# A change to a kernel

A Trainium2 kernel in raw Bass. Each change is traced through the code before it is run; then its result is given, and at the end why.

## The inputs

From the reference program:

~~~python
D_MODEL = 1024
BATCH = 1
SEQ = 1024
DEPTH = 1
DEC_BATCH = 8
DEC_SEQ = 8
PAST_LEN = 1024
PAGE_SIZE = 128
N_HEADS = 8
HEAD_DIM = 64
V_DIM = 2 * HEAD_DIM
QK_WIDTH = N_HEADS * 2 * HEAD_DIM
ATTN_WIDTH = N_HEADS * V_DIM
POOL_WINDOWS = (2, 4, 8, 16)
N_POOL_GROUPS = len(POOL_WINDOWS)
POOL_WIDTH = 1024
POOL_GROUP = POOL_WIDTH // N_POOL_GROUPS
POOL_BUF = max(POOL_WINDOWS) - 1
D_FF = 2816
CONV_W = 3
FFN_BUF = CONV_W - 1
Q_BLOCK = 128
EPS = 1e-6
NEG = -1e30
IN_WIDTH = 2 * QK_WIDTH + ATTN_WIDTH + POOL_WIDTH + 2 * D_MODEL
SPLITS = (QK_WIDTH, 2 * QK_WIDTH, 2 * QK_WIDTH + ATTN_WIDTH,
          2 * QK_WIDTH + ATTN_WIDTH + POOL_WIDTH,
          2 * QK_WIDTH + ATTN_WIDTH + POOL_WIDTH + D_MODEL)
kernel_name = "diffattn_pool_gated_hybrid_step"
~~~

The reference program's inputs, by name, type and shape:

~~~text
x_prompt: float32 [1, 1024, 1024]
x_sample: float32 [8, 8, 1024]
cache_k: float32 [1, 80, 128, 8, 128]
cache_v: float32 [1, 80, 128, 8, 128]
state_pool: float32 [1, 8, 15, 1024]
state_ffn_conv: float32 [1, 8, 2, 5632]
page_table: int32 [8, 8]
norm_mix: float32 [1, 1024]
w_in: float32 [1, 1024, 6144]
q_norm: float32 [1, 2, 64]
k_norm: float32 [1, 2, 64]
lambda_q1: float32 [1, 64]
lambda_k1: float32 [1, 64]
lambda_q2: float32 [1, 64]
lambda_k2: float32 [1, 64]
head_norm: float32 [1, 8, 128]
w_pool: float32 [1, 4, 256, 256]
pool_scale: float32 [1, 4, 256]
w_attn_branch: float32 [1, 1024, 1024]
w_pool_branch: float32 [1, 1024, 1024]
w_out: float32 [1, 1024, 1024]
norm_ffn: float32 [1, 1024]
w_up: float32 [1, 1024, 5632]
conv_w: float32 [1, 3, 5632]
conv_b: float32 [1, 5632]
w_down: float32 [1, 2816, 1024]
~~~

## The kernel

This version passes the check below. Parts that the changes do not touch are left out, as marked.

~~~python
from contextlib import ExitStack
import concourse.bass as bass
from concourse import mybir
F32 = mybir.dt.float32
F32R = mybir.dt.float32r
I32 = mybir.dt.int32
ALU = mybir.AluOpType
ACT = mybir.ActivationFunctionType
AX = mybir.AxisListType
P = 128
EPS = 1e-6
NEG = -1e30
# ... lines 13 to 19 left out
):
    D = x_prompt.shape[2]
    KT = D // P
    SEQ = x_prompt.shape[1]
    NB, NS = x_sample.shape[0], x_sample.shape[1]
    NSAMP = NB * NS
    TOK = SEQ + NSAMP
    QT = SEQ // P
    TT = QT + 1
    NH, VD = cache_k.shape[3], cache_k.shape[4]
    HD = VD // 2
    PAGE = cache_k.shape[2]
    NPG = page_table.shape[1]
# ... lines 33 to 43 left out
    def rows(t):
        return P if t < QT else NSAMP
# ... lines 46 to 74 left out
    ident = const("ident", [P, P])
# ... lines 76 to 78 left out
    qT_s = const("qT_s", [P, NH, NSAMP])
    kT_s = const("kT_s", [P, NH + 1, NSAMP])
# ... lines 81 to 87 left out
    row_max = const("row_max", [P, 2, 2])
# ... lines 89 to 105 left out
    raw = [r(f"raw{i}", [P, TT, 3 * VD]) for i in range(2)]
    qT = [r(f"qT{i}", [P, SEQ]) for i in range(2)]
    kT = [r(f"kT{i}", [P, SEQ]) for i in range(2)]
    e_at = r.at
    E = [r(f"E{i}", [P, 2, SEQ]) for i in range(2)]
    pt_at = r.at
    PTs = [r(f"PTs{i}", [P, 4 * P]) for i in range(2)]
    osb_at = r.at
    osb = r("osb", [P, QT // 2, VD])
    sq = r("sq", [P, 3, 2 * VD])
    PAIRS = KT - 1
    both = r("both", [P, PAIRS, 2 * NSAMP], F32R)
# ... lines 118 to 126 left out
    with ctx:
        PS = ctx.enter_context(nc.psum_tensor("PS", [P, 8, 512], F32))
        scores_ps = PS[:, 0:4, :].rearrange("p (c b) n -> p c (b n)", c=2)
        PJ, B_PT, B_O = 4, 6, 7
        def sem(name):
            return ctx.enter_context(nc.semaphore(name))
# ... lines 133 to 152 left out
        pj_full = sem("pj_full")
        pj_free = sem("pj_free")
        lower_copied = sem("lower_copied")
        sumsq_qk = sem("sumsq_qk")
# ... lines 157 to 164 stand in the diff
        p_ready = sem("p_ready")
        pt_full = sem("pt_full")
        pt_free = sem("pt_free")
        kv_st = [sem(f"kv_st{i}") for i in range(2)]
        o_st = [sem(f"o_st{i}") for i in range(2)]
        class Step:
            def __init__(self, eng, s):
                self.eng, self.s, self.n = eng, s, 0
            def __call__(self, ins):
                self.n = self.n + 1
                ins.then_inc(self.s, 1)
# ... lines 176 to 197 stand in the diff
                bank = 2 * (t % 2) + half
                if t >= 2:
                    e.wait_ge(lo_x, 2 * (t - 2) + half + 1)
                for j in range(4):
                    kt = 4 * half + j
                    ins = e.transpose(PS[:, bank, j * P:j * P + rows(t)],
                                      xt[t % 3][0:rows(t), kt * P:(kt + 1) * P],
                                      ident[0:rows(t), 0:rows(t)])
                ins.then_inc(tr_x, 1)
        def pe_project(e, n, slot, s, between, first=False):
            if s == 0 and not first:
                e.wait_ge(w_tail, n * 3 + 3)
            e.wait_ge(pj_free, n * TT + s + 1)
            bank = PJ + (slot + s) % 2
            for i in range(KT):
                kt = i
                if s == QT:
                    kt = 0 if i == 0 else KT - 1 if i == 1 else i - 1
                if i in between:
                    between[i]()
                if first and kt in (0, 3, 6):
                    e.wait_ge(w_tail, kt // 3 + 1)
                h3 = w_hi[slot][:, kt, :, :].rearrange("p a b -> p (a b)")
                l3 = w_lo[slot][:, kt, :, :].rearrange("p a b -> p (a b)")
                if s == QT and kt < PAIRS:
                    out = PS[:, bank, 0:3 * VD]
                    e.matmul(out, both[:, kt, :], h3, start=kt == 0, stop=False)
                    ins = e.matmul(out, both[:, kt, :], l3, start=False, stop=kt == PAIRS - 1)
                    continue
                a_hi = act_hi[:, kt, s * P:s * P + rows(s)]
                a_lo = act_lo[:, kt, s * P:s * P + rows(s)]
                out = PS[0:rows(s), bank, 0:3 * VD]
                e.matmul(out, a_hi, h3, start=kt == 0, stop=False)
# ... lines 231 to 326 stand in the diff
            for s in range(TT):
                if s + 1 < TT:
                    pe_norm_transposes(e, s + 1)
# ... lines 330 to 336 stand in the diff
            pe_head(e, NH - 2, 0, True)
            pe_head(e, NH - 1, 1, False)
        SPLITS = [(0, 3), (3, 6), (6, KT)]
        def act_split_w(e, m, slot, piece):
            a, b = SPLITS[piece]
            if isinstance(m, int) and m == 0:
                e.wait_ge(w0_ld[piece], 48)
            elif piece == 0:
                e.wait_ge(w_ld, m * 48)
            e.activation(w_hi[slot][:, a:b, :, :], w_raw[:, a:b, :, :], ACT.Copy).then_inc(w_head, 1)
        def act_evac_projection(e, n, slot, s, stored):
            if s == 0:
                e.wait_ge(kv_st[slot], stored * 64 + 1)
                e.wait_ge(pj_free, n * TT + 2)
# ... lines 351 to 425 stand in the diff
                         accum_out=sst[0:rows(t), t % 4, 0:1]).then_inc(sumsq_x, 1)
        def act_phase1(e):
            e.wait_ge(sst_set, 1)
            for t in range(3):
# ... lines 430 to 432 left out
                act_split_w(e, 0, 0, t)
            for t in range(TT):
                for half in range(2):
                    e.wait_ge(tr_x, 2 * t + half + 1)
                    if t == QT:
                        k0, k1 = 4 * half, min(4 * half + 4, PAIRS)
                        e.activation(both[:, k0:k1, 0:NSAMP], PS[:, 2 * (t % 2) + half, 0:(k1 - k0) * P]
                                     .rearrange("p (a b) -> p a b", b=P)[:, :, 0:NSAMP], ACT.Copy)
                    e.activation(act_hi[:, 4 * half:4 * half + 4, t * P:t * P + rows(t)],
                                 PS[:, 2 * (t % 2) + half, :].rearrange("p (a b) -> p a b", b=P)[:, :, 0:rows(t)],
                                 ACT.Copy).then_inc(hi_x, 1)
                if t + 3 < TT:
                    e.wait_ge(sumsq_x, t + 3)
                    act_sumsq_x(e, t + 3)
                if t >= 1:
                    act_evac_projection(e, 0, 0, t - 1, 0)
# ... lines 449 to 457 stand in the diff
                for slot in range(2):
                    act_head(e, i * 2 + slot, slot, True, True, i + slot)
            act_head(e, NH - 2, 0, True, False, NH // 2 - 1)
            act_head(e, NH - 1, 1, False, False, 0)
        def dve_normalize_x(e, t):
            e.wait_ge(rstd_x, t + 1)
            e.scalar_tensor_tensor(out=xt[t % 3][0:rows(t), :], in0=xt[t % 3][0:rows(t), :],
                                   scalar=rst[0:rows(t), t % 4, 0:1], in1=gain_x[0:rows(t), :],
                                   op0=ALU.mult, op1=ALU.mult).then_inc(xn_x, 1)
        def dve_tail_x(e, t):
            for half in range(2):
                e.wait_ge(hi_x, 2 * t + half + 1)
                src = PS[:, 2 * (t % 2) + half, :].rearrange("p (a b) -> p a b", b=P)[:, :, 0:rows(t)]
# ... lines 471 to 474 left out
                e.tensor_tensor(act_lo[:, 4 * half:4 * half + 4, t * P:t * P + rows(t)], src,
                                act_hi[:, 4 * half:4 * half + 4, t * P:t * P + rows(t)].bitcast(F32),
                                ALU.subtract).then_inc(lo_x, 1)
        def dve_add_upper(e, n, slot):
            e.wait_ge(lower_copied, n + 1)
            dst = raw[slot][0:NSAMP, QT, :]
            e.tensor_tensor(dst, dst, PS[NSAMP:2 * NSAMP, PJ + (slot + QT) % 2, 0:3 * VD], ALU.add).then_inc(pj_free, 1)
        def dve_sumsq_qk(e, step, n, slot, g):
            e.wait_ge(pj_free, n * TT + 3 * g + 3 + 2)
            src = raw[slot][:, 3 * g:3 * g + 3, 0:2 * VD]
            step(e.tensor_tensor(sq[:, :, :], src, src, ALU.mult))
            e.tensor_reduce(ss[:, 0:12].rearrange("p (t c) -> p t c", t=3),
                            sq[:, :, :].rearrange("p t (c d) -> p t c d", d=HD), AX.X, ALU.add).then_inc(sumsq_qk, 1)
        def dve_scale_qk(e, n, slot, g):
            e.wait_ge(rstd_qk, n * 3 + g + 1)
            src = raw[slot][:, 3 * g:3 * g + 3, 0:2 * VD].rearrange("p t (c d) -> p t c d", d=HD)
            e.tensor_tensor(src, src, rs[:, 0:12].rearrange("p (t c) -> p t c", t=3).unsqueeze(3)
# ... lines 492 to 501 stand in the diff
            n = (s + 1) * P
            b = s % 2
            step(e.reciprocal(rden[:, b, :], den[:, b, :]))
            e.tensor_scalar(E[b][:, 0, 0:n], E[b][:, 0, 0:n], rden[:, b, 0:1], None, ALU.mult)
            step(e.tensor_scalar(rden[:, b, 1:2], rden[:, b, 1:2], neglam[:, 0:1], None, ALU.mult))
            e.scalar_tensor_tensor(out=E[b][:, 0, 0:n], in0=E[b][:, 1, 0:n], scalar=rden[:, b, 1:2],
                                   in1=E[b][:, 0, 0:n], op0=ALU.mult, op1=ALU.add).then_inc(p_ready, 1)
        def dve_head(e, step, h, slot, proj):
            for s in range(TT):
# ... lines 511 to 518 left out
                if proj and s in (3, 6):
                    dve_sumsq_qk(e, step, h + 1, 1 - slot, s // 3 - 1)
                if proj and s in (4, 7):
                    dve_scale_qk(e, h + 1, 1 - slot, s // 3 - 1)
                if proj and s == QT:
                    dve_add_upper(e, h + 1, 1 - slot)
        DVE_HEAD = 4 * QT + 3
        def dve_phase1(e, step):
            e.memset(sst[:, :, :], 1.0).then_inc(sst_set, 1)
            for slot in range(2):
                step(e.memset(raw[slot][NSAMP:P, QT, :], 0.0))
# ... lines 530 to 544 left out
            e.tensor_reduce(lam_s[:, 0:2], lam_v[:, 0:2, :], AX.X, ALU.add).then_inc(lam_step, 1)
# ... lines 546 to 566 left out
        def pool_rstd(e, step, dst, src, width, n):
            step(e.tensor_tensor(dst, src, inv_n[n][:, 0:width], ALU.mult))
            step(e.tensor_tensor(dst, dst, eps_t[0:dst.shape[0], 0:width], ALU.add))
            return e.tensor_tensor(dst, dst, neghalf[0:dst.shape[0], 0:width], ALU.pow)
# ... lines 571 to 573 left out
        def pool_gain_qk(e, n, slot, g):
            e.wait_ge(scaled_qk, n * 3 + g + 1)
            part = raw[slot][:, 3 * g:3 * g + 3, 0:2 * VD]
            e.tensor_tensor(part, part, gain_qk[:, :].unsqueeze(1).to_broadcast([P, 3, 2 * VD]),
                            ALU.mult).then_inc(gained_qk, 1)
        def pool_split_w(e, m, slot, piece):
            a, b = SPLITS[piece]
            e.wait_ge(w_head, m * 3 + piece + 1)
            e.tensor_tensor(w_lo[slot][:, a:b, :, :], w_raw[:, a:b, :, :],
                            w_hi[slot][:, a:b, :, :].bitcast(F32), ALU.subtract).then_inc(w_tail, 1)
        def pool_head(e, step, h, slot, proj, split):
# ... lines 585 to 604 stand in the diff
            step(e.memset(eps_t[:, :], EPS))
            for n, tile in inv_n.items():
                step(e.memset(tile[:, :], 1.0 / n))
            e.affine_select(out=ident[:, :], in_=ident[:, :], compare_op=ALU.not_equal, fill=1.0, base=0,
                            pattern=[[-1, P]], channel_multiplier=1).then_inc(consts, 1)
            e.sem_inc(pj_free, 2)
            for s in (fm_free, fm_full):
                e.sem_inc(s, 2 + N_U)
            for s in (kv_st[0], kv_st[1], o_st[1], os_st[0], os_st[1], st_st, os_full, os_copied, pt_free,
                      exp_done, pts_copied):
# ... lines 615 to 618 left out
            step(e.memset(kT_s[:, NH, :], 0.0))
# ... lines 620 to 627 left out
        def pool_phase1(e, step):
            for t in range(TT):
                e.wait_ge(sumsq_x, t + 1)
                pool_rstd(e, step, rst[:, t % 4, 0:1], sst[:, t % 4, 0:1], 1, D).then_inc(rstd_x, 1)
                if t < 3:
                    pool_split_w(e, 0, 0, t)
# ... lines 634 to 638 left out
            pool_split_w(e, 1, 1, 0)
# ... lines 640 to 656 left out
        def sp_load_w(e, m):
            for x in range(3):
                e.dma_start(w_raw[:, :, x, :], w_in_v[:, :, bass.ds(m * VD + x * D, VD)]).then_inc(w_ld, 16)
        def sp_store_kv(e, h, slot):
            e.wait_ge(gained_qk, h * 3 + 3)
            for dst_p, dst_s, x in ((k_prompt, k_sample, 1), (v_prompt, v_sample, 2)):
                e.dma_start(dst_p[0, 0][:, bass.ds(h, 1), :].rearrange("(t p) a d -> p t (a d)", p=P),
                            raw[slot][:, 0:QT, x * VD:(x + 1) * VD]).then_inc(kv_st[slot], 16)
                e.dma_start(dst_s[0][:, :, bass.ds(h, 1), :].rearrange("b q a d -> (b q) (a d)"),
                            raw[slot][0:NSAMP, QT, x * VD:(x + 1) * VD]).then_inc(kv_st[slot], 16)
        def sp_load_x(e, t):
# ... lines 668 to 670 left out
            e.dma_start(xt[t % 3][0:rows(t), :], src).then_inc(x_ld[t % 3], 16)
# ... lines 672 to 711 left out
        HG = NH // 2
# ... lines 713 to 751 left out
        N_FP = 6
# ... lines 753 to 755 left out
        V_LAG = 11
        STEPS = NB * NPG + V_LAG
        places = [1, 3, 5] + [b * NPG + j for b in range(1, NB) for j in (0, 2, 4, 6)] + [NB * NPG, NB * NPG + 2]
# ... lines 759 to 763 left out
        def pe_chunk(e, p, between):
            n, c = divmod(p, NC)
            use = NH * TT + p
            if c == 0:
                e.wait_ge(fw_tail, n + 1)
            e.wait_ge(pj_free, use + 1)
            c0, cw = CHUNKS[c]
            for kt in range(KT):
                if kt in between:
                    between[kt]()
                for w, x, first, last in ((fw_hi, act_hi, True, False), (fw_hi, act_lo, False, False), (fw_lo, act_hi, False, True)):
                    ins = e.matmul(PS[:, PJ + use % 2, 0:cw], w[n % 2][:, kt, :], x[:, kt, c0:c0 + cw],
                                   start=first and kt == 0, stop=last and kt == KT - 1)
            ins.then_inc(pj_full, 1)
        def act_chunk(e, p):
            n, c = divmod(p, NC)
            use = NH * TT + p
            c0, cw = CHUNKS[c]
            if p == 0:
                e.wait_ge(pj_free, use + 2)
            if c == 0 and n > N_FP:
                act_spill(e, n - 1)
            if c == 0 and n >= N_FP + 2:
                e.wait_ge(ga_st[(n - N_FP) % 2], 16 * ((n - N_FP) // 2))
            e.wait_ge(pj_full, use + 1)
            dst = sig_p[:, n, c0:c0 + cw] if n < N_FP else ga_ring[(n - N_FP) % 2][:, c0:c0 + cw]
            e.activation(dst, PS[:, PJ + use % 2, 0:cw], ACT.Copy).then_inc(pj_free, 1)
            if c == NC - 1 and n + 2 <= N_U:
                fm_head(e, n + 2, n % 2)
        def act_spill(e, n):
            m = n - N_FP
            e.wait_ge(pj_free, 2 + NH * TT + NC * (n + 1))
            e.dma_start(ga_dram[:, m, :], ga_ring[m % 2][:, :]).then_inc(ga_st[m % 2], 16)
        def pool_chunk(e, p):
            n, c = divmod(p, NC)
            if c == NC - 1 and n + 2 <= N_U:
                fm_tail(e, n + 2, n % 2)
                e.wait_ge(fw_tail, n + 3)
        def sp_chunk(e, p):
            n, c = divmod(p, NC)
# ... lines 804 to 810 stand in the diff
                e.wait_ge(kv_st[i], NH // 2 * 64 + 1)
        def pe_key_page(e, b, j):
            g = b * NPG + j
            e.wait_ge(k_ld[g % RK], 16 * (g // RK + 1))
            for odd in range(2):
                idx = 2 * j + odd
                e.wait_ge(kt_copied, b * KT_PER + idx - 1 if idx else b * KT_PER)
                for q in range(HG):
                    h = 2 * q + odd
                    ins = e.transpose(PS[:, B_KT + odd, q * PAGE:(q + 1) * PAGE], k_pg[g % RK][:, h * VD:(h + 1) * VD], ident[:, :])
# ... lines 821 to 835 left out
        def pe_new_scores(e, b):
            for odd in range(2):
                for q in range(HG):
                    h = 2 * q + odd
                    ins = e.matmul(PS[4 * NS * q:4 * NS * (q + 1), B_NEW, 0:NSAMP], queries(b, h), kT_s[:, h, :],
                                   start=odd == 0, stop=odd == 1)
            ins.then_inc(sc_new, 1)
        def pe_probs(e, b):
            e.wait_ge(pick_done, b + 1)
            for j in range(NPG):
                ins = e.matmul(PS[:, B_PTS, j * NH * NS:(j + 1) * NH * NS], es[b % 2][:, j * PAGE:(j + 1) * PAGE],
                               pick_r[b % 2][:, :], start=True, stop=True)
# ... lines 848 to 854 stand in the diff
            if j == 0:
                e.wait_ge(pts_copied, 2 * b + 3)
            g = b * NPG + j
# ... lines 858 to 871 left out
        def pages_at(step):
            keys = divmod(step, NPG) if step < NB * NPG else None
            scores = divmod(step - 1, NPG) if 1 <= step <= NB * NPG else None
            values = divmod(step - V_LAG, NPG) if step >= V_LAG else None
            return keys, scores, values
        def pe_phase2(e):
            for step in range(STEPS):
                keys, scores, values = pages_at(step)
# ... lines 880 to 883 left out
                if values:
                    pe_value_page(e, *values)
                    if values[1] == NPG - 1:
                        pe_value_page(e, values[0], NPG)
# ... lines 888 to 896 left out
        def act_key_page(e, b, j):
            for odd in range(2):
# ... lines 899 to 902 left out
                e.activation(ktp[idx % 4][:, :], PS[:, B_KT + odd, :], ACT.Copy).then_inc(kt_copied, 1)
# ... lines 904 to 910 left out
        def act_take_values(e, b):
            e.wait_ge(os_st[b % 2], b // 2 * (16 * NH) + 1)
            e.wait_ge(os_full, b + 2)
            e.activation(os_sb[b % 2][:, :], PS[:, B_OS, 0:2 * VD], ACT.Copy).then_inc(os_copied, 1)
        def act_phase2(e):
            e.wait_ge(o_st[0], NH * 16)
            e.wait_ge(o_st[1], NH * 16 + 1)
            for step in range(STEPS):
                keys, scores, values = pages_at(step)
# ... lines 920 to 925 left out
                if values and values[0] >= 1 and values[1] < 4:
                    if values[1] == 0:
                        e.wait_ge(os_copied, values[0] + 1)
# ... lines 929 to 936 left out
        def dve_keys(e, step, b):
# ... lines 938 to 946 left out
            step(e.tensor_reduce(smax[:, par, 1:2], s_new[:, par, :], AX.X, ALU.max))
# ... lines 948 to 970 left out
        def pool_queries(e, step, b):
# ... lines 972 to 974 left out
            for c in range(2):
                dst = q_blk[b % 2][:, :].rearrange("p (g r x) -> p g r x", g=HG, r=2)
                src = qT_s[:, :, :].rearrange("p (g r) t -> p g r t", g=HG)
                ins = e.tensor_copy(dst[c * HD:(c + 1) * HD, :, :, c * NS:(c + 1) * NS],
                                    src[c * HD:(c + 1) * HD, :, :, b * NS:(b + 1) * NS])
                if c == 0:
                    step(ins)
# ... lines 982 to 992 stand in the diff
                pool_chunk(e, p)
            for s in range(STEPS):
                b, j = divmod(s, NPG)
# ... lines 996 to 999 left out
        def sp_load_page(e, g, ring, sems, cache):
            page = e.value_load(pgt[0:1, g:g + 1], min_val=0, max_val=NPHYS - 1)
            e.dma_start(ring[g % len(ring)][:, :], cache[0, bass.ds(page, 1)].rearrange("a p h d -> (a p) (h d)")
# ... lines 1003 to 1013 left out
        def after_first(j):
            return not (isinstance(j, int) and j == 0)
        def sp_phase2(e):
            e.wait_ge(pg_ld, 16)
            e.wait_ge(pj_full, NH * TT)
# ... lines 1019 to 1025 stand in the diff
            for p in range(TT):
                sp_chunk(e, p)
            phase1_over(e)
            for g in range(RV):
# ... lines 1030 to 1131 left out
        def fm_head(e, n, slot, kts=KT):
            e.wait_ge(fw_ld, weights(n) * 16 + 16)
            if isinstance(n, int) and n < N_FILL + 2:
                if n >= 2:
                    e.wait_ge(pj_full, NH * TT + NC * (n - 1))
            elif isinstance(n, int) and n == N_PB:
                fm_done(e, N_PL + KT // 2 - 1)
            else:
                fm_done(e, n - 2)
            e.activation(fw_hi[slot][:, 0:kts, :], fw_raw[:, 0:kts, :], ACT.Copy).then_inc(fw_head, 1)
        def fm_tail(e, n, slot, kts=KT):
            e.wait_ge(fw_head, weights(n) + 1)
            e.tensor_tensor(fw_lo[slot][:, 0:kts, :], fw_raw[:, 0:kts, :],
                            fw_hi[slot][:, 0:kts, :].bitcast(F32), ALU.subtract).then_inc(fw_tail, 1)
        def pe_fm_tile(e, n, slot, hi, lo, ready=None):
# ... lines 1147 to 1195 left out
        def pe_phase3(e):
            e.wait_ge(prep_ld, PREP_LOADS * 16)
            e.wait_ge(os_copied, NB + 1)
            e.wait_ge(pj_free, 2 + NH * TT + NC * N_FILL)
# ... lines 1200 to 1208 left out
            def u_rows_transpose(m):
# ... lines 1210 to 1212 left out
                e.transpose(PS[0:NSAMP + BUF, 7, 0:P], u_col[m % 2][:, :], ident[:, :]).then_inc(ur_full, 1)
            def prefix_transpose(m):
                if m:
                    e.wait_ge(pre_copied, m)
                e.transpose(PS[:, 6, 0:NB * BUF], sp_rows[:, m * P:(m + 1) * P],
                            ident[0:NB * BUF, 0:NB * BUF]).then_inc(pre_full, 1)
# ... lines 1219 to 1248 left out
        def act_phase3(e):
            phase2_over(e)
            e.wait_ge(prep_full, 1)
            for m in range(KT):
# ... lines 1253 to 1263 left out
                e.activation(samples[:, :, 0:BUF], PS[:, 6, 0:NB * BUF].rearrange("p (b x) -> p b x", b=NB),
                             ACT.Copy).then_inc(pre_copied, 1)
# ... lines 1266 to 1268 left out
                e.activation(ext[:, BUF + 2 * CW:BUF + SEQ], PS[:, b + 2, 0:SEQ - 2 * CW], ACT.Copy).then_inc(u_ready, 1)
                e.activation(samples[:, :, BUF:BUF + NS],
                             PS[:, b + 2, SEQ - 2 * CW:TOK - 2 * CW].rearrange("p (b x) -> p b x", b=NB),
                             ACT.Copy).then_inc(fm_free, 1)
# ... lines 1273 to 1287 left out
            def d_parts(kts):
                for kt in kts:
                    e.activation(act_hi[:, kt, :], dT[:, kt, :], ACT.Copy).then_inc(d_head, 1)
# ... lines 1291 to 1301 left out
            def o_part(idx, n_rows, c0):
                e.wait_ge(ot_done, idx * 2 + 2)
                e.activation(act_hi[:, :, bass.ds(c0, n_rows)], o_tmp[:, :, 0:n_rows], ACT.Copy).then_inc(o_head, 1)
# ... lines 1305 to 1309 left out
            def merged_head(n, m, slot, pair):
# ... lines 1311 to 1313 left out
                e.activation(flat(m_hi, m), sa_ring[slot][:, :], ACT.Copy).then_inc(m_head, 1)
# ... lines 1315 to 1327 left out
            e.activation(m_hi[:, KT - 1, :], sa_ring[1][:, :], ACT.Copy).then_inc(m_head, 1)
        def act_u_rows(e, m):
            e.wait_ge(ur_full, m + 1)
            e.activation(u_rows[:, m * P:(m + 1) * P], PS[0:NSAMP + BUF, 7, 0:P], ACT.Copy).then_inc(ur_copied, 1)
        def dve_pool_tile(e, step, m):
# ... lines 1333 to 1336 left out
            while sh < win:
                dst = u_sum[k % 2]
# ... lines 1339 to 1352 left out
        def dve_normalize_o(e, step, idx, n_rows=P):
# ... lines 1354 to 1362 left out
            e.tensor_tensor(v, v, rst[0:n_rows, 0, 0:NH].unsqueeze(2).to_broadcast([n_rows, NH, VD]), ALU.mult).then_inc(scaled_o, 1)
        def dve_take_o(e, idx, n_rows, c0):
# ... lines 1365 to 1370 left out
            e.tensor_tensor(act_lo[:, :, bass.ds(c0, n_rows)], o_tmp[:, :, 0:n_rows],
                            act_hi[:, :, bass.ds(c0, n_rows)].bitcast(F32), ALU.subtract).then_inc(o_tail, 1)
# ... lines 1373 to 1497 left out
        def sp_phase3(e):
# ... lines 1499 to 1515 left out
            with e.Fori(0, KT - 1) as i:
                e.wait_ge(o_tr, i * 2 + 2)
                e.dma_start(o_tile[:, :], o_dram[bass.ds(i * P, P), :]).then_inc(o_ld, 16)
# ... lines 1519 to 1528 left out
            def load_behind_merge(i, slot):
                e.wait_ge(m_sum, i + 1)
                e.dma_start(wo_raw[:, bass.ds(i, 1), :], w_out[0, bass.ds(i * P, P), :].unsqueeze(1)).then_inc(wo_ld, 16)
                e.wait_ge(m_tail, i + 1)
                e.dma_start(sa_ring[slot][:, :].unsqueeze(1), ga_dram[:, bass.ds(i + 2, 1), :]).then_inc(sa_ld[slot], 16)
# ... lines 1534 to 1595 left out
        def act_wo_head(e, kt):
# ... lines 1597 to 1599 left out
            e.activation(wo_hi[:, kt, :], wo_raw[:, kt, :], ACT.Copy).then_inc(wo_head, 1)
# ... lines 1601 to 1604 left out
        def act_phase4(e):
            for kt in range(2, KT):
                act_wo_head(e, kt)
            for t in range(TT + 1):
                if t < TT:
# ... lines 1610 to 1612 left out
                    e.activation(PS[0:rows(t), 4:6, :].rearrange("p a b -> p (a b)"), x1[0:rows(t), t, :], ACT.Square,
                                 accum_out=sst[0:rows(t), t % 4, 0:1]).then_inc(sumsq_h, 1)
                if t:
                    for half in range(2):
                        e.wait_ge(tr_h, 2 * (t - 1) + half + 1)
                        ps, hi, _ = h_half(t - 1, half)
                        e.activation(hi, ps, ACT.Copy).then_inc(hi_h, 1)
        def dve_phase4(e, step):
# ... lines 1621 to 1624 left out
            for t in range(TT):
# ... lines 1626 to 1629 left out
                e.tensor_tensor(v, v, PS[0:rows(t), 2 * (t % 2):2 * (t % 2) + 2, :], ALU.add).then_inc(x1_done, 1)
# ... lines 1631 to 1633 left out
                e.scalar_tensor_tensor(out=xn[0:rows(t), :], in0=x1[0:rows(t), t, :], scalar=rst[0:rows(t), t % 4, 0:1],
                                       in1=gain_h[0:rows(t), :], op0=ALU.mult, op1=ALU.mult).then_inc(xn_h, 1)
# ... lines 1636 to 1645 left out
        def sp_phase4(e):
            e.wait_ge(m_tail, KT)
            for t in range(TT):
                e.wait_ge(wo_tail, min(t, KT - 1) + 1)
                src = x_prompt[0, t * P:(t + 1) * P, :] if t < QT else x_sample.rearrange("b q d -> (b q) d")
                e.dma_start(x1[0:rows(t), t, :], src).then_inc(x1_ld, 16)
# ... lines 1652 to 1667 left out
        DOWN_USES = 2 * TT + 1
# ... lines 1669 to 1706 left out
        def pe_down(e, j, par):
            e.wait_ge(st_copied, 4 * j + 4)
            waited = False
            for u, (what, t, half) in enumerate(down_uses(j)):
                use = j * DOWN_USES + u
                e.wait_ge(dn_free, use + 1)
                bank = 6 + (par + u) % 2
# ... lines 1714 to 1749 left out
        def act_f_head(e, j, par, k):
# ... lines 1751 to 1753 left out
            e.activation(f_hi[i][:, SEQ:TOK].rearrange("p (b x) -> p b x", b=NB), samples(f_c[1], slice(0, NS)),
                         ACT.Copy).then_inc(f_head, 1)
        def act_phase5(e):
            e.wait_ge(f_zeros, 1)
            def unit(j, par, end):
                for q in range(4):
# ... lines 1760 to 1770 left out
                    if q >= 2 and not end:
# ... lines 1772 to 1774 left out
                        e.activation(wd_hi[k][:, :], wd_raw[:, :], ACT.Copy).then_inc(wd_head, 1)
# ... lines 1776 to 1781 left out
                    e.activation(samples(ext, slice(2, 2 + NS)),
                                 PS[:, b + 2, SEQ - 2 * CW:TOK - 2 * CW].rearrange("p (b x) -> p b x", b=NB),
                                 ACT.Copy).then_inc(fm_free, 1)
                    a = (q % 2) * FT + 2 * j + q // 2
                    pre = ffn_pre[:, :, :, :].rearrange("p a b c -> p (a b) c")[:, bass.ds(a, 1), :]
                    e.activation(samples(ext, slice(0, 2)), pre.rearrange("p a (b r) -> p (a b) r", b=NB),
                                 ACT.Copy).then_inc(ext_ready, 1)
                    if end and q == 3:
                        act_wd_last(e, j, 0)
            def act_wd_last(e, j, k):
                e.wait_ge(wd_ld, (2 * j + k) * 16 + 16)
                fm_done(e, N_UP + 4 * j + 2 + k)
                e.activation(wd_last[k][0], wd_raw[:, :], ACT.Copy).then_inc(wd_head, 1)
# ... lines 1795 to 1800 left out
            e.activation(y_part[0:NSAMP, :], x1[NSAMP:P, QT, :], ACT.Copy).then_inc(y_upper, 1)
        def dve_conv(e, step, j, par, q, between=lambda: None):
            x = 4 * j + q
            e.wait_ge(ext_ready, x + 1)
            dst = st_col[par][:, 2 * (q % 2) + q // 2, :]
# ... lines 1806 to 1817 left out
        def dve_product(e, j, par, k, between=lambda: None):
# ... lines 1819 to 1828 left out
        def dve_down(e, j, par, first=0, end=None):
            for u, (what, t, half) in list(enumerate(down_uses(j)))[first:end]:
                e.wait_ge(dn_full, j * DOWN_USES + u + 1)
                bank = 6 + (par + u) % 2
# ... lines 1833 to 1880 left out
        def sp_wait_states(e, j):
            e.wait_ge(dn_free, j * DOWN_USES + (7 if isinstance(j, int) and j == UNITS - 1 else 2 + DOWN_USES))
# ... lines 1883 to 1888 left out
        def sp_load_down(e, kt):
            if after_first(kt):
                e.wait_ge(wd_tail, kt)
            e.dma_start(wd_raw[:, :], w_down[0, bass.ds(kt * P, P), :]).then_inc(wd_ld, 16)
        def sp_phase5(e):
# ... lines 1894 to 1910 left out
            for t in range(TT):
# ... lines 1912 to 1915 left out
                dst = y_prompt[0, t * P:(t + 1) * P, :] if t < QT else y_sample.rearrange("b q d -> (b q) d")
                e.dma_start(dst, x1[0:rows(t), t, :]).then_inc(y_st, 16)
# ... lines 1918 to 1987 left out
~~~

## The check

Each version is built for the chip and then run in the instruction-level simulator with its race detector on. The run must end, and the outputs must be finite and agree with the reference within bounds. A version can fail by a data race, a semaphore race, a deadlock, NaN or inf, wrong values, a read of memory that it has not written, or a refusal by the build. The simulator fills memory that was never written with NaN and refuses most reads of bytes that still belong to an earlier tile. The race detector takes semaphore waits and drains, with what follows from them, as order. Queue order serves between TensorE's matmuls and transposes, except in the row-tile case below; on another engine it does not order a compute instruction's write after an earlier compute instruction's read, whatever the distance. It also counts as data races, when nothing orders them, two engines on one PSUM bank and 32-partition quadrant, reads included; two matmuls from different row tiles of one tiling mode into one bank and quadrant; and two Pool instructions in which different Q7 cores both read or both write the same 16 partitions, the cores being counted from each operand's start partition. A wait on an engine's compute instruction covers its earlier compute instructions. Most reads of SBUF or PSUM bytes last written under another tensor's name are refused, padding included.

## Change 1, to the kernel above

~~~diff
--- before.py
+++ after.py
@@ -157,8 +157,10 @@
         rstd_qk = sem("rstd_qk")
         scaled_qk = sem("scaled_qk")
         gained_qk = sem("gained_qk")
-        b7_full = sem("b7_full")
-        b7_free = sem("b7_free")
+        qk_full = sem("qk_full")
+        qk_free = sem("qk_free")
+        o_full = sem("o_full")
+        o_free = sem("o_free")
         s_full = sem("s_full")
         negm_ready = sem("negm_ready")
         exp_done = sem("exp_done")
@@ -176,22 +178,15 @@
                 self.eng.wait_ge(self.s, self.n)
             def loop(self, i, per):
                 self.n = self.n + i * per
-        def bank_uses(proj):
-            order, n = {}, 0
-            for s in range(TT):
-                if s == 2 or (proj and s in (5, 8)):
-                    order["q", s], order["k", s] = n, n + 1
-                    n += 2
-                if s >= 1:
-                    order["o", s] = n
-                    n += 1
-            return order, n
-        USES, USES_PER = bank_uses(True)
-        LAST_USES, LAST_USES_PER = bank_uses(False)
-        FIRST_USES = 4
+        QK_FIRST, QK_PER = 4, 6
         PT_AT = [0, 1, 2, 3, 4, 6, 8, 10, 12]
-        def b_use(h, proj, key):
-            return FIRST_USES + h * USES_PER + (USES if proj else LAST_USES)[key]
+        O_AT = 3 * P
+        def qk_part(h, slot, proj, place):
+            for n, sl, g, places in ((h, slot, 2, (3, 4)), (h + 1, 1 - slot, 0, (5, 6)), (h + 1, 1 - slot, 1, (8, 9))):
+                if place in places and (g == 2 or proj):
+                    part = places.index(place)
+                    return n, sl, g, part, QK_FIRST + h * QK_PER + 2 * ((g + 1) % 3) + part
+            return None
         def pe_norm_transposes(e, t):
             e.wait_ge(xn_x, t + 1)
             for half in range(2):
@@ -231,96 +226,95 @@
                 e.matmul(out, a_hi, l3, start=False, stop=False)
                 ins = e.matmul(out, a_lo, h3, start=False, stop=s < QT and kt == KT - 1)
             ins.then_inc(pj_full, 1)
-        def pe_qk_transposes(e, n, slot, g, use, parts=(0, 1)):
-            for part in parts:
-                if part == 0:
-                    e.wait_ge(gained_qk, n * 3 + g + 1)
-                e.wait_ge(b7_free, use + part)
-                for j in range(3):
-                    t = 3 * g + j
-                    ins = e.transpose(PS[:, B_O, j * P:j * P + rows(t)],
-                                      raw[slot][0:rows(t), t, part * VD:(part + 1) * VD],
-                                      ident[0:rows(t), 0:rows(t)])
-                ins.then_inc(b7_full, 1)
-        def qk_group(h, slot, proj, s):
-            if s == 2:
-                return h, slot, 2, b_use(h, proj, ("q", 2))
-            if proj and s in (5, 8):
-                return h + 1, 1 - slot, s // 3 - 1, b_use(h, proj, ("q", s))
-            return None
+        def pe_qk_transposes(e, n, slot, g, part, use, values):
+            if part == 0:
+                e.wait_ge(gained_qk, n * 3 + g + 1)
+            e.wait_ge(qk_free, use)
+            if not isinstance(values, int) or values:
+                e.wait_ge(o_free, values)
+            for j in range(3):
+                t = 3 * g + j
+                ins = e.transpose(PS[:, B_O, j * P:j * P + rows(t)],
+                                  raw[slot][0:rows(t), t, part * VD:(part + 1) * VD],
+                                  ident[0:rows(t), 0:rows(t)])
+            ins.then_inc(qk_full, 1)
+        def scores_of(s):
+            n = (s + 1) * P
+            if s < 2:
+                return PS[:, s, 0:2 * n].rearrange("p (c n) -> p c n", c=2)
+            return scores_ps[:, :, 0:n]
         def pe_scores(e, h, slot, s):
-            if s == 0:
-                e.wait_ge(b7_free, FIRST_USES - 1 + h * USES_PER)
-            e.wait_ge(exp_done, h * QT + s + 1)
+            if s % 3 == 0:
+                e.wait_ge(qk_free, QK_FIRST - 2 + h * QK_PER + 2 * (s // 3))
+            if s != 1:
+                e.wait_ge(exp_done, h * QT + s + 1)
             n = (s + 1) * P
             for c in range(2):
                 for b in range(0, n, 512):
                     w = min(512, n - b)
-                    ins = e.matmul(PS[:, 2 * c + b // 512, 0:w],
+                    ins = e.matmul(scores_of(s)[:, c, b:b + w],
                                    qT[slot][c * HD:(c + 1) * HD, s * P:(s + 1) * P],
                                    kT[slot][c * HD:(c + 1) * HD, b:b + w], start=True, stop=True)
             ins.then_inc(s_full, 1)
-        def pe_probs_transpose(e, h, s, g):
+        def probs_tail_bank(slot, s):
+            return 1 if s >= QT - 2 else PJ + (1 - slot + s) % 2
+        def pe_probs_transpose(e, h, slot, s, g):
             if g == 0:
                 e.wait_ge(p_ready, h * QT + s + 1)
-            use = h * PT_AT[QT] + PT_AT[s] + g
-            e.wait_ge(pt_free, use + 1)
+                e.wait_ge(pt_free, h * PT_AT[QT] + PT_AT[s] + 1)
+                bank = B_PT
+            elif s < QT - 2:
+                e.wait_ge(pj_free, (h + 1) * TT + s + 2 + 1)
+                bank = probs_tail_bank(slot, s)
+            else:
+                e.wait_ge(exp_done, h * QT + QT + 1)
+                bank = probs_tail_bank(slot, s)
             for j in range(min(4, s + 1 - 4 * g)):
                 kt = 4 * g + j
-                ins = e.transpose(PS[:, B_PT, j * P:(j + 1) * P],
+                ins = e.transpose(PS[:, bank, j * P:(j + 1) * P],
                                   E[s % 2][:, 0, kt * P:(kt + 1) * P], ident[:, :])
             ins.then_inc(pt_full, 1)
-        def pe_values(e, h, slot, s, use_o):
-            e.wait_ge(b7_free, use_o)
+        def pe_values(e, h, slot, proj, s):
+            e.wait_ge(o_free, h * QT + s)
+            places = [p for p in range(s + 3 if s < QT - 1 else QT + 2) if qk_part(h, slot, proj, p)]
+            if places:
+                e.wait_ge(qk_free, qk_part(h, slot, proj, places[-1])[-1] + 1)
             for kt in range(s + 1):
                 g = kt // 4
                 use = h * PT_AT[QT] + PT_AT[s] + g
                 if kt % 4 == 0:
                     e.wait_ge(pt_free, use + 2)
-                ins = e.matmul(PS[:, B_O, 0:VD], PTs[(PT_AT[s] + g) % 2][:, (kt % 4) * P:(kt % 4 + 1) * P],
+                ins = e.matmul(PS[:, B_O, O_AT:O_AT + VD], PTs[(PT_AT[s] + g) % 2][:, (kt % 4) * P:(kt % 4 + 1) * P],
                                raw[slot][:, kt, 2 * VD:3 * VD], start=kt == 0, stop=kt == s)
-            ins.then_inc(b7_full, 1)
+            ins.then_inc(o_full, 1)
         def pe_head(e, h, slot, proj):
-            for s in range(TT):
-                if s < QT:
-                    pe_scores(e, h, slot, s)
-                def first_group():
-                    if s >= 1:
-                        pe_probs_transpose(e, h, s - 1, 0)
-                def second_group():
-                    if s >= 5:
-                        pe_probs_transpose(e, h, s - 1, 1)
-                group = qk_group(h, slot, proj, s)
-                def q_part():
-                    if group:
-                        pe_qk_transposes(e, *group, parts=(0,))
-                def k_part():
-                    if group:
-                        pe_qk_transposes(e, *group, parts=(1,))
-                def matmuls(between):
-                    if proj:
-                        pe_project(e, h + 1, 1 - slot, s, between)
-                    else:
-                        pe_chunk(e, s, between)
-                def first_and_q():
-                    first_group()
-                    q_part()
-                def q_and_first():
-                    q_part()
-                    first_group()
-                def k_and_second():
-                    k_part()
-                    second_group()
-                if s == QT:
-                    matmuls({3: q_and_first, 5: k_and_second})
-                elif s < 5:
-                    matmuls({2: first_and_q, 5: k_part})
+            def project(s, between={}):
+                if proj:
+                    pe_project(e, h + 1, 1 - slot, s, between)
                 else:
-                    first_group()
-                    q_part()
-                    matmuls({2: second_group, 5: k_part})
-                if s >= 1:
-                    pe_values(e, h, slot, s - 1, b_use(h, proj, ("o", s)))
+                    pe_chunk(e, s, between)
+            def probs(s, place):
+                pe_probs_transpose(e, h, slot, s, 0)
+                if s >= 4:
+                    pe_probs_transpose(e, h, slot, s, 1)
+                part = qk_part(h, slot, proj, place)
+                if part:
+                    pe_qk_transposes(e, *part, h * QT + s)
+            def last_two():
+                pe_values(e, h, slot, proj, QT - 2)
+                probs(QT - 1, QT + 1)
+            for s in range(2):
+                pe_scores(e, h, slot, s)
+            for s in range(2):
+                project(s)
+            for s in range(2, QT):
+                probs(s - 2, s)
+                pe_scores(e, h, slot, s)
+                pe_values(e, h, slot, proj, s - 2)
+                project(s)
+            probs(QT - 2, QT)
+            project(QT, {4: last_two})
+            pe_values(e, h, slot, proj, QT - 1)
         def pe_phase1(e):
             e.wait_ge(consts, 1)
             pe_norm_transposes(e, 0)
@@ -330,7 +324,8 @@
                 e.wait_ge(lo_x, 2 * s + 2)
                 pe_project(e, 0, 0, s, {}, first=s == 0)
                 if s in (5, 8):
-                    pe_qk_transposes(e, 0, 0, s // 3 - 1, 2 * (s // 3 - 1))
+                    for part in range(2):
+                        pe_qk_transposes(e, 0, 0, s // 3 - 1, part, 2 * (s // 3 - 1) + part, 0)
             with e.Fori(0, NH // 2 - 1) as i:
                 for slot in range(2):
                     pe_head(e, i * 2 + slot, slot, True)
@@ -351,75 +346,70 @@
             e.wait_ge(pj_full, n * TT + s + 1)
             e.activation(raw[slot][0:rows(s), s, :], PS[0:rows(s), PJ + (slot + s) % 2, 0:3 * VD],
                          ACT.Copy).then_inc(lower_copied if s == QT else pj_free, 1)
-        def act_evac_qk(e, n, slot, g, use, parts=(0, 1)):
-            for part in parts:
-                dst, dst_s = ((qT, qT_s), (kT, kT_s))[part]
-                e.wait_ge(b7_full, use + part + 1)
-                w = 3 * P if g < 2 else 2 * P
-                if g < 2:
-                    e.activation(dst[slot][:, 3 * g * P:3 * g * P + w], PS[:, B_O, 0:w],
-                                 ACT.Copy).then_inc(b7_free, 1)
-                else:
-                    e.activation(dst_s[:, bass.ds(n, 1), :], PS[:, B_O, w:w + NSAMP].unsqueeze(1), ACT.Copy)
-                    e.activation(dst[slot][:, 3 * g * P:3 * g * P + w], PS[:, B_O, 0:w],
-                                 ACT.Copy).then_inc(b7_free, 1)
-        def act_evac_probs(e, h, s, g):
+        def act_evac_qk(e, n, slot, g, part, use):
+            dst, dst_s = ((qT, qT_s), (kT, kT_s))[part]
+            e.wait_ge(qk_full, use + 1)
+            w = 3 * P if g < 2 else 2 * P
+            if g == 2:
+                e.activation(dst_s[:, bass.ds(n, 1), :], PS[:, B_O, w:w + NSAMP].unsqueeze(1), ACT.Copy)
+            e.activation(dst[slot][:, 3 * g * P:3 * g * P + w], PS[:, B_O, 0:w],
+                         ACT.Copy).then_inc(qk_free, 1)
+        def act_evac_probs(e, h, slot, s, g):
             use = h * PT_AT[QT] + PT_AT[s] + g
             e.wait_ge(pt_full, use + 1)
             w = min(4, s + 1 - 4 * g) * P
-            e.activation(PTs[(PT_AT[s] + g) % 2][:, 0:w], PS[:, B_PT, 0:w], ACT.Copy).then_inc(pt_free, 1)
+            bank = probs_tail_bank(slot, s) if g else B_PT
+            e.activation(PTs[(PT_AT[s] + g) % 2][:, 0:w], PS[:, bank, 0:w], ACT.Copy).then_inc(pt_free, 1)
         def act_exp(e, h, s):
             e.wait_ge(negm_ready, h * QT + s + 1)
             n = (s + 1) * P
             for c in range(2):
-                ins = e.activation(E[s % 2][:, c, 0:n], scores_ps[:, c, 0:n], ACT.Exp,
+                ins = e.activation(E[s % 2][:, c, 0:n], scores_of(s)[:, c, :], ACT.Exp,
                                    bias=negm[:, s % 2, c:c + 1], scale=SCALE,
                                    accum_out=den[:, s % 2, c:c + 1])
             ins.then_inc(exp_done, 1)
         def act_head(e, h, slot, proj, split, stored):
-            for s in range(TT):
-                if split and s in (0, 3, 6):
-                    if s == 0:
-                        e.wait_ge(pj_full, h * TT + TT)
-                    act_split_w(e, h + 2, slot, s // 3)
-                elif proj and not split and s in (0, 3):
-                    if s == 0:
-                        e.wait_ge(pj_full, h * TT + TT)
-                    fm_head(e, s // 3, s // 3)
-                group = qk_group(h, slot, proj, s)
-                def take_matmuls():
-                    if proj:
-                        act_evac_projection(e, h + 1, 1 - slot, s, stored)
-                    else:
-                        act_chunk(e, s)
-                if group and s == QT:
-                    act_evac_qk(e, *group, parts=(0,))
-                if s >= 1:
-                    act_evac_probs(e, h, s - 1, 0)
-                if group and s < QT:
-                    act_evac_qk(e, *group, parts=(0,))
-                if group and s == QT:
-                    act_evac_qk(e, *group, parts=(1,))
-                if s >= 5:
-                    act_evac_probs(e, h, s - 1, 1)
-                if s < QT:
-                    act_exp(e, h, s)
-                if group and s < QT:
-                    act_evac_qk(e, *group, parts=(1,))
-                take_matmuls()
-                if s >= 1:
-                    use = b_use(h, proj, ("o", s))
-                    if s == 1:
-                        e.wait_ge(o_st[1], h * 16 + 1)
-                    if s == QT // 2 + 1:
-                        e.wait_ge(o_st[0], h * 16 + 16)
-                    e.wait_ge(b7_full, use + 1)
-                    e.activation(osb[:, (s - 1) % (QT // 2), :], PS[:, B_O, 0:VD], ACT.Copy).then_inc(b7_free, 1)
-                if s in (QT // 2, QT):
-                    half = s // (QT // 2) - 1
-                    e.wait_ge(b7_free, use + 1)
+            def probs(s, place):
+                act_evac_probs(e, h, slot, s, 0)
+                if s >= 4:
+                    act_evac_probs(e, h, slot, s, 1)
+                part = qk_part(h, slot, proj, place)
+                if part:
+                    act_evac_qk(e, *part)
+            def values(s):
+                if s == 0:
+                    e.wait_ge(o_st[1], h * 16 + 1)
+                if s == QT // 2:
+                    e.wait_ge(o_st[0], h * 16 + 16)
+                e.wait_ge(o_full, h * QT + s + 1)
+                e.activation(osb[:, s % (QT // 2), :], PS[:, B_O, O_AT:O_AT + VD], ACT.Copy).then_inc(o_free, 1)
+                if s % (QT // 2) == QT // 2 - 1:
+                    half = s // (QT // 2)
+                    e.wait_ge(o_free, h * QT + s + 1)
                     e.dma_start(o_dram[half * SEQ // 2:(half + 1) * SEQ // 2, bass.ds(h * VD, VD)]
                                 .rearrange("(t p) d -> p t d", p=P), osb[:, :, :]).then_inc(o_st[half], 16)
+            def take_matmuls(s):
+                if proj:
+                    act_evac_projection(e, h + 1, 1 - slot, s, stored)
+                else:
+                    act_chunk(e, s)
+            for s in range(QT):
+                if s >= 2:
+                    probs(s - 2, s)
+                    values(s - 2)
+                act_exp(e, h, s)
+                if s == 0 and proj:
+                    e.wait_ge(pj_full, h * TT + TT)
+                if split and s in (0, 1, 3):
+                    act_split_w(e, h + 2, slot, (0, 1, 3).index(s))
+                elif proj and not split and s in (0, 3):
+                    fm_head(e, s // 3, s // 3)
+                take_matmuls(s)
+            probs(QT - 2, QT)
+            values(QT - 2)
+            probs(QT - 1, QT + 1)
+            take_matmuls(QT)
+            values(QT - 1)
         def act_sumsq_x(e, t):
             e.wait_ge(x_ld[t % 3], 16 * (t // 3 + 1))
             e.activation(junk[0:rows(t), :], xt[t % 3][0:rows(t), :], ACT.Square,
@@ -449,9 +439,11 @@
                 if t >= 6:
                     act_split_w(e, 1, 1, t - 6)
                 if t == 6:
-                    act_evac_qk(e, 0, 0, 0, 0)
+                    for part in range(2):
+                        act_evac_qk(e, 0, 0, 0, part, part)
             act_evac_projection(e, 0, 0, TT - 1, 0)
-            act_evac_qk(e, 0, 0, 1, 2)
+            for part in range(2):
+                act_evac_qk(e, 0, 0, 1, part, 2 + part)
             e.wait_ge(lam_step, 1)
             e.activation(lam_s[:, 2:4], lam_s[:, 0:2], ACT.Exp).then_inc(lam_step, 1)
             with e.Fori(0, NH // 2 - 1) as i:
@@ -492,10 +484,9 @@
                             .to_broadcast([P, 3, 4, HD]), ALU.mult).then_inc(scaled_qk, 1)
         def dve_max(e, step, h, s):
             e.wait_ge(s_full, h * QT + s + 1)
-            n = (s + 1) * P
-            diag = scores_ps[:, :, s * P:n]
+            diag = scores_of(s)[:, :, s * P:(s + 1) * P]
             step(e.tensor_tensor(diag, diag, causal[:, :].unsqueeze(1).to_broadcast([P, 2, P]), ALU.add))
-            step(e.tensor_reduce(row_max[:, s % 2, :], scores_ps[:, :, 0:n], AX.X, ALU.max))
+            step(e.tensor_reduce(row_max[:, s % 2, :], scores_of(s), AX.X, ALU.max))
             e.tensor_scalar(negm[:, s % 2, :], row_max[:, s % 2, :], -SCALE, None, ALU.mult).then_inc(negm_ready, 1)
         def dve_probs(e, step, h, s):
             e.wait_ge(exp_done, h * QT + s + 2)
@@ -585,20 +576,16 @@
             for s in range(TT):
                 if s == 0:
                     pool_rstd_qk(e, step, h, 2)
-                    if split:
-                        pool_split_w(e, h + 2, slot, 0)
-                    elif proj:
-                        fm_tail(e, 0, 0)
+                if split and s in (0, 1, 3):
+                    pool_split_w(e, h + 2, slot, (0, 1, 3).index(s))
+                elif proj and not split and s in (0, 3):
+                    fm_tail(e, s // 3, s // 3)
                 if s == 1:
                     pool_gain_qk(e, h, slot, 2)
                 if proj and s in (4, 7):
                     pool_gain_qk(e, h + 1, 1 - slot, s // 3 - 1)
                 if proj and s in (3, 6):
                     pool_rstd_qk(e, step, h + 1, s // 3 - 1)
-                    if split:
-                        pool_split_w(e, h + 2, slot, s // 3)
-                    elif s == 3:
-                        fm_tail(e, 1, 1)
         def pool_constants(e, step):
             step(e.memset(ident[:, :], 0.0))
             step(e.memset(neghalf[:, :], -0.5))
@@ -804,7 +791,7 @@
             if c == 0 and n >= 1 and n + 2 <= N_U:
                 fm_load(e, n + 2, gate_cols(n + 2) if n + 2 < N_U else w_in_cols(COL_U))
         def phase1_over(e):
-            e.wait_ge(b7_free, b_use(NH - 1, False, ("o", TT - 1)) + 1)
+            e.wait_ge(o_free, NH * QT)
             e.wait_ge(o_st[0], NH * 16)
             e.wait_ge(o_st[1], NH * 16 + 1)
             for i in range(2):
@@ -848,7 +835,7 @@
             ins.then_inc(pts_full, 1)
             e.wait_ge(os_copied, b + 1)
             if b == 0:
-                e.wait_ge(b7_free, b_use(NH - 1, False, ("o", TT - 1)) + 1)
+                e.wait_ge(o_free, NH * QT)
             e.matmul(PS[:, B_OS, 2 * VD:2 * VD + NH * NS], es[b % 2][:, PASTK:PASTK + PAGE], pick_r[b % 2][:, :],
                      start=True, stop=True).then_inc(pts_full, 1)
         def pe_value_page(e, b, j):
@@ -982,11 +969,11 @@
             ins.then_inc(qb_ready, 1)
             e.wait_ge(qb_ready, b + 1)
         def pool_phase2(e, step):
-            e.wait_ge(b7_free, b_use(NH - 2, True, ("o", TT - 1)) + 1)
+            e.wait_ge(o_free, (NH - 1) * QT)
             e.wait_ge(kv_st[0], NH // 2 * 64 + 1)
             for par in range(2):
                 step(e.memset(q_blk[par][:, :], 0.0))
-            e.wait_ge(b7_free, b_use(NH - 1, False, ("k", 2)) + 1)
+            e.wait_ge(qk_free, QK_FIRST + (NH - 1) * QK_PER + 2)
             for b in range(2):
                 pool_queries(e, step, b)
             for p in range(TT):
@@ -1019,7 +1006,7 @@
             for g in range(2):
                 sp_load_keys(e, g)
             sp_store_kv(e, NH - 1, 1)
-            e.wait_ge(b7_free, b_use(NH - 2, True, ("o", TT - 1)) + 1)
+            e.wait_ge(o_free, (NH - 1) * QT)
             e.wait_ge(kv_st[0], NH // 2 * 64 + 1)
             for g in range(2, RK):
                 sp_load_keys(e, g)
~~~

### Trace

1. The diff in order.
 - Semaphores: `b7_full`/`b7_free` become `qk_full`, `qk_free`, `o_full`, `o_free`.
 - Counting: `bank_uses` and `b_use` go. `QK_FIRST, QK_PER = 4, 6`, `O_AT = 3 * P` and `qk_part` arrive.
 - PE: `pe_qk_transposes` does one part, in bank 7 columns 0:384. `scores_of` puts s = 0 in bank 0 and s = 1 in bank 1, and later s in banks 0 to 3. The probs tail goes to a PJ bank or bank 1. Values go to bank 7 columns 384:512. `pe_head` runs probs and values two steps behind the scores.
 - ACT: evacuations, exp and `act_head` follow the same order. Weight pieces move to s = 0, 1, 3.
 - DVE: `dve_max` reads `scores_of(s)`.
 - Pool: split pieces move likewise.
 - Phase edges: waits are renamed to `o_free`/`qk_free`.

2. Do the `qk_free` counts fit? Phase 1 has uses 0 to 3. Head h has `4 + 6h + 2*((g+1)%3) + part`, so g=2 gives 4 and 5, g=0 gives 6 and 7, g=1 gives 8 and 9 at h=0. Scores at s=0 wait for 6h+2: at h=0 this is 2 (g=0 of phase 1), at h=1 it is 8, past uses 6 and 7. At s=3 the wait is 6h+4 and at h=1 gives 10, past uses 8 and 9. At s=6 it is 6h+6, past uses 4+6h and 5+6h. Head 7 has only g=2, ending at count 48, and Pool waits for 4+42+2 = 48. The counts match the uses.

3. Can PE write bank 7 while ACT reads the other column range? The part at `probs(s, ...)` waits `o_free >= h*QT + s`; the earlier values of this head are 0 to s-1, so all are copied. `pe_values(s)` waits for `o_free >= h*QT+s` and for the last place up to s+2. For s=6 the range is 0 to 8, before place 9 is issued; for s=7 it is 0 to 9. At h=0, s=0 `places` is empty, while phase 1's use 3 may be unread. The call still runs `e.wait_ge(pt_free, use + 2)`. That increment is on ACT's copy of probs 0, issued after `act_evac_qk(e, 0, 0, 1, ...)`, and a wait on an engine's compute instruction covers its earlier compute instructions. Bank 7 is ordered.

4. Is the probs tail in a PJ bank safe? At loop 6, s=4, slot 0: bank `PJ + (1+4)%2` = 5. `pj_free >= (h+1)*9 + 7` with two initial increments means projections 0 to 4 are taken, the last one in bank 5 included. Project 6 reuses bank 5, but `pe_values(4)` before it waits `pt_free` for use 5, the copy out of that bank. In head 7 the chunk bank is `PJ + (72+p)%2`, equal to `PJ + (0+s)%2` at slot 1. For s = 6 and 7 the tail uses bank 1 after `exp_done >= h*8+9`, all eight exps with the initial one. The s=7 tail follows `pt_free >= h*12+11`, which covers use 9. Closed by those waits.

5. Does PTs get overwritten early? ACT's copy for row s waits a `pt_full` whose transpose follows `pe_values(s-1)` on PE. Use-2 belongs to row s-1 or earlier. At the end `last_two` runs values 6 before probs 7. E[s%2] is similar: exp(s) follows `act_evac_probs` of s-2, hence PE's transposes of it.

6. Does the skipped wait at s=1 leave bank 1 exposed? Scores 0 already waited for `exp_done >= h*8+1`, the whole previous head. The tail's last read of bank 1 is covered by `pe_values(7)` waiting `pt_free`. Between engines, bank 1 is clear.

7. Does each score pair keep its own bank? The old destination was `PS[:, 2 * c + b // 512, 0:w]`, so c=0 wrote bank 0 or 1 and c=1 bank 2 or 3. The new code for s=0 returns `PS[:, s, 0:2 * n].rearrange("p (c n) -> p c n", c=2)` with n=128: c=0 writes bank 0 columns 0:128 and c=1 bank 0 columns 128:256. At s=1, n=256: c=0 is bank 1 columns 0:256 and c=1 bank 1 columns 256:512. The bytes are disjoint and fit 512 columns.

8. Which array rows do the two matmuls use? The operands are `qT[slot][c * HD:(c + 1) * HD, ...]` and the same slice of kT. VD is 128, so HD is 64: c=0 reads partitions 0:64 and c=1 reads 64:128. These are the two row tiles of the 64-row mode. Each output covers M=128 partitions, thus all four quadrants of the bank. The Trainium skill's PSUM page states that two TensorE writes from different row tiles of one tiling mode into one bank and quadrant collide, raising error 1004 or giving wrong sums.

9. Does anything separate them? The body is `for c in range(2): for b in range(0, n, 512):` with one trip of b for n=128 or 256. No wait, drain or other instruction lies between the matmuls; the only `then_inc` follows the second. Queue order does not serve across row tiles in this check. Disjoint columns do not help, since the conflict is by bank and quadrant. It arises at head 0, s=0, on every schedule, and again at s=1. For s=2, n=384: c=0 is bank 0 and c=1 bank 2, still separate. The two small rows are therefore at fault.

10. Could a hang come first? ACT now runs exp(0) before waiting `pj_full >= h*9+9`; both depend on earlier PE work. Piece 1 at ACT s=1 feeds Pool s=1 before `pool_gain_qk(..., 2)`, needed by PE only at place 3; exp(1) needs only scores 1, issued before. Project 8 waits for project 6's evacuation, which ACT performs at loop 6 before the last probs. g=0 of the next head needs projections 0 to 2, taken by ACT loop 2, then DVE and Pool s=3 and 4, before PE place 5. DVE's order in the left-out lines is not visible, but no cycle shows in the printed ones.

11. Weighing: counts, cross-engine bank use and progress hold in the printed lines. The certain fault is the pair of row-tiled score matmuls sharing bank 0, then bank 1, unordered. It should be reported as a PSUM bank data race at the first head's first scores.

Verdict before the run: it fails with a data race (chance of passing: 4 in 100).

### Result

The version failed with a data race.

~~~text
PsumBankConflict: PSUM bank conflict (core 0): PE WRITE(PS) and the earlier PE WRITE(PS) both use PSUM bank 0, partitions 0-31, and nothing orders them: the earlier instruction is PE instruction #294 and engine PE is only synchronized with PE instructions through #290. PSUM collision: two Tensor Engine matmuls from different row tiles (stationary operands at SBUF partitions 0 and 64, tiling mode 64x128) write the same PSUM bank quadrant (partitions 0-127 and 0-127) without ordering. The PE array runs different row tiles of one tiling mode concurrently; on trn2 this is NRT error 1004 (PSUM_COLLISION) at 4 or more fp32 columns per matmul and silently wrong sums at 1-2 columns.
Prior Instruction I-8182 :  PE Matmult wait:S[exp_done]>=R[PE_tmp_8179] out=[dt.float32@PS_set:[[4096, 128], [1, 128]]] in=[dt.float32@kT0_85_set:[[1024, 64], [1, 128]], dt.float32@qT0_83_set:[[1024, 64], [1, 128]]] start_tensor_calc=True stop_tensor_calc=True tile_size=(64, 128) tile_position=(0, 0) 
Current Instruction I-8183 :  PE Matmult out=[dt.float32@PS_set+128:[[4096, 128], [1, 128]]] in=[dt.float32@kT0_85_set+65536:[[1024, 64], [1, 128]], dt.float32@qT0_83_set+65536:[[1024, 64], [1, 128]]] start_tensor_calc=True stop_tensor_calc=True tile_size=(64, 128) tile_position=(64, 0)  update:S[s_full]++1
~~~

## Trying a fix

Steps 7 to 9 found it: instruction I-8183, row position 64 at `PS_set+128`, follows I-8182, row position 0, unordered in bank 0; s = 1 repeats it in bank 1. The repair can give each c its own bank while rows 0 and 1 stay apart.

~~~diff
--- before.py
+++ after.py
@@ -242,5 +242,5 @@
             n = (s + 1) * P
             if s < 2:
-                return PS[:, s, 0:2 * n].rearrange("p (c n) -> p c n", c=2)
+                return scores_ps[:, :, s * 512:s * 512 + n]
             return scores_ps[:, :, 0:n]
         def pe_scores(e, h, slot, s):
~~~

Row 0 now uses banks 0 and 2, row 1 banks 1 and 3, so each bank keeps one row tile and the two rows still overlap. Scores 1 newly touch bank 3, but scores 0 waited for all earlier exps, and scores 2 wait for both small exps. Matmul, max and exp share the view. The main risk is a second fault in the reordered heads or in left-out lines. Chance of passing: 79 in 100.

The patched version passed the check.

The patched version passed: the scores collision is gone, and no second fault showed in the reordered heads or the left-out lines that the forecast held as a risk. The patch cures the fault by placement and adds no wait. Scores 1 still run without an `exp_done` wait of their own, so the change keeps its overlap; only the packing of both c into one bank is taken back. The one line mends s = 0 and s = 1 together; the patched version was not run on a chip.

## Why change 1 failed

The deciding rule is in the message and on the PSUM page of the Trainium skill: different row tiles of one tiling mode may not write one bank and quadrant unordered, whatever the columns.

In the kernel before the change, `PS[:, 2 * c + b // 512, 0:w]` kept c = 0 in banks 0 and 1 and c = 1 in banks 2 and 3, so the two row tiles never met in a bank.

A chip would be harmed too: at 128 columns per matmul the page gives error 1004.

The trace in hindsight. Steps 7 to 9 decided it: step 7 placed both c in bank 0, step 8 named the row tiles and all four quadrants, and step 9 found no wait between the two matmuls. The counts recheck: 48 for `qk_free` at the end of head 7, bank 5 for the s = 4 tail at slot 0, `pt_free >= h*12+11`. The pass of the patched version, which differs from the failing one only in `scores_of`, settles for the simulator the questions closed in steps 2 to 6 and the hang question of step 10. Step 10 rested partly on left-out DVE lines and said so. The collision in bank 1 at s = 1 follows from the code; the failing run stopped before it.

To carry over. When a change packs matmul outputs more tightly in PSUM, take each matmul's row tile from its operands' start partitions and check that unordered matmuls from different row tiles of one tiling mode keep separate banks or quadrants; disjoint columns and queue order are not enough.
